# A change to a kernel

A Trainium2 kernel in Tile for eight cores. Each change is traced through the code before it is run; then its result is given, and at the end why.

## The inputs

From the reference program:

~~~python
D_MODEL = 1024
BATCH = 1
SEQ = 1024
DEPTH = 1
GRID_W = 64
CTX_LEN = 256
N_HEADS = 8
N_KV_HEADS = 2
HEAD_DIM = 128
Q_PER_KV = N_HEADS // N_KV_HEADS
ATTN_WIDTH = N_HEADS * HEAD_DIM
KV_WIDTH = N_KV_HEADS * HEAD_DIM
WINDOW = 128
BLOCK = 128
ROPE_THETA = 10000.0
D_RNN = D_MODEL
N_LRU_BLOCKS = 16
LRU_BLOCK = D_RNN // N_LRU_BLOCKS
LRU_C = 8.0
LRU_CONV_W = 4
LRU_CONV_LEFT = 2
N_DIRS = 2
D_FF = 3 * D_MODEL
FFN_CONV_W = 3
N_MOD = 6
EPS = 1e-6
NEG_INF = -1e30
IN_SPLITS = (D_RNN, D_RNN, ATTN_WIDTH, KV_WIDTH, KV_WIDTH, D_MODEL, D_MODEL)
D_IN = sum(IN_SPLITS)
kernel_name = 'hybrid_rglru_swa_convffn_prefix_dit'
_drawn_inputs = setup_float32
def setup_float32(seed: int = 0) -> dict:
    key = jax.random.key(0)
    ks = jax.random.split(key, 32)
    def nrm(k, shape, scale):
        return jax.random.normal(k, shape, jnp.float32) * scale
    u = jax.random.uniform(ks[14], (DEPTH, N_DIRS, D_RNN), jnp.float32, 0.9, 0.999)
    a0 = u ** (1.0 / LRU_C)
    return {
        'x': nrm(ks[0], (BATCH, SEQ, D_MODEL), 1.0),
        'c': nrm(ks[1], (BATCH, D_MODEL), 1.0),
        'ctx': nrm(ks[2], (BATCH, CTX_LEN, D_MODEL), 1.0),
        'c_ctx': nrm(ks[3], (D_MODEL,), 1.0),
        'w_mod': nrm(ks[4], (DEPTH, D_MODEL, N_MOD * D_MODEL), 0.5 * D_MODEL ** -0.5),
        'b_mod': nrm(ks[5], (DEPTH, N_MOD * D_MODEL), 0.02),
        'norm1_w': 1.0 + nrm(ks[6], (DEPTH, D_MODEL), 0.02),
        'w_in': nrm(ks[7], (DEPTH, D_MODEL, D_IN), D_MODEL ** -0.5),
        'lru_conv_w': nrm(ks[8], (DEPTH, LRU_CONV_W, D_RNN), LRU_CONV_W ** -0.5),
        'lru_conv_b': nrm(ks[9], (DEPTH, D_RNN), 0.02),
        'gate_a_w': nrm(ks[10], (DEPTH, N_DIRS, N_LRU_BLOCKS, LRU_BLOCK, LRU_BLOCK), LRU_BLOCK ** -0.5),
        'gate_a_b': nrm(ks[11], (DEPTH, N_DIRS, D_RNN), 0.02),
        'gate_x_w': nrm(ks[12], (DEPTH, N_DIRS, N_LRU_BLOCKS, LRU_BLOCK, LRU_BLOCK), LRU_BLOCK ** -0.5),
        'gate_x_b': nrm(ks[13], (DEPTH, N_DIRS, D_RNN), 0.02),
        'lru_lambda': jnp.log(a0) - jnp.log1p(-a0),
        'sink_logit': nrm(ks[15], (DEPTH, N_HEADS), 0.5),
        'w_o_rnn': nrm(ks[16], (DEPTH, D_RNN, D_MODEL), D_RNN ** -0.5),
        'w_o_attn': nrm(ks[17], (DEPTH, ATTN_WIDTH, D_MODEL), ATTN_WIDTH ** -0.5),
        'w_out': nrm(ks[18], (DEPTH, D_MODEL, D_MODEL), D_MODEL ** -0.5),
        'norm2_w': 1.0 + nrm(ks[19], (DEPTH, D_MODEL), 0.02),
        'w_up': nrm(ks[20], (DEPTH, D_MODEL, 2 * D_FF), D_MODEL ** -0.5),
        'ffn_conv_w': nrm(ks[21], (DEPTH, FFN_CONV_W, 2 * D_FF), FFN_CONV_W ** -0.5),
        'ffn_conv_b': nrm(ks[22], (DEPTH, 2 * D_FF), 0.02),
        'w_down': nrm(ks[23], (DEPTH, D_FF, D_MODEL), D_FF ** -0.5),
        'final_norm_w': 1.0 + nrm(ks[24], (D_MODEL,), 0.02),
    }
def setup_float32(seed=0):
    import zlib
    import numpy as np
    out = dict(_drawn_inputs(seed))
    spreads = {}
    factors = {'ctx': 2.918,
     'norm1_w': 6.571,
     'gate_a_b': 21.744,
     'gate_x_b': 8.0,
     'sink_logit': 8.0,
     'norm2_w': 8.0,
     'ffn_conv_b': 8.0,
     'final_norm_w': 8.028}
    for name, (base, spread) in spreads.items():
        noise = np.random.default_rng([zlib.crc32(name.encode()), seed]).standard_normal(out[name].shape)
        drawn = base * np.exp(spread * noise) if base else spread * noise
        out[name] = __import__('jax').numpy.asarray(drawn.astype(out[name].dtype))
    for name, factor in factors.items():
        out[name] = (out[name] * factor).astype(out[name].dtype)
    return out
def setup_inputs():
    return {k: jnp.asarray(v).astype(jnp.bfloat16) for k, v in setup_float32(0).items()}
~~~

## The kernel

This version passes the check below. Parts that the changes do not touch are left out, as marked.

~~~python
import numpy as np
import concourse.bass as bass
from concourse import mybir
from concourse.libnrt import PhysicalAddress, get_dma_mask_from_physical, logical_to_physical_core_id
BF = mybir.dt.bfloat16
F32 = mybir.dt.float32
OP = mybir.AluOpType
AF = mybir.ActivationFunctionType
AX = mybir.AxisListType
CORES = ("core_a", "core_b", "hbm")
GROUPS = [list(range(8))]
NEG = -1e30
EPS = 1e-6
def input_shard_spec():
    return {
        "x": (None, CORES, None),
        "ctx": (None, CORES, None),
        "c": (None, CORES),
        "c_ctx": (CORES,),
        "w_mod": (None, CORES, None),
        "lru_conv_w": (None, None, CORES),
        "lru_conv_b": (None, CORES),
# ... lines 23 to 29 left out
def _consts():
# ... lines 31 to 48 left out
    cs = np.zeros((2, 128, 64))
    for k, full in enumerate((cos, sin)):
        cs[k, 0:64, 0:16] = full[0:64, ::64]
        cs[k, 64:128] = full[64:128, 0:64]
    return np.concatenate([ident, perm, mprev, mnext, cs[0], cs[1], cos, sin], axis=1)
def _bc(ap, n):
    dims = [list(d) for d in ap.ap]
    return bass.AP(tensor=ap.tensor, offset=ap.offset, ap=[dims[0], [0, n]] + dims[1:])
def kernel(tc, ins, outs):
    nc = tc.nc
    from ml_dtypes import bfloat16
    cst_d = nc.inline_tensor(_consts().astype(bfloat16), name="cst")
    E = mybir.EngineType
    with (
        tc.sbuf_pool(name="base", bufs=1) as base,
        tc.psum_pool(name="ps", bufs=2) as ps,
        tc.manual_schedule(engines={E.PE, E.Activation, E.DVE, E.SP, E.Pool}),
    ):
        _body(tc, nc, ins, outs, cst_d, base, ps)
def _body(tc, nc, ins, outs, cst_d, base, ps):
    V, S, G, T = nc.vector, nc.scalar, nc.gpsimd, nc.tensor
    dma = nc.sync.dma_start
    sc_q = float(128 ** -0.5)
    SYNC = mybir.DependencyInfo(mybir.DependencyClass.Sync, mybir.DependencyReason.DATA)
    def after(d, inst):
        tc.add_manual_dep(d.ins, inst.ins.name, SYNC, reason="pace the load")
        return d
    def carve(ap):
        return ap.rearrange("p (a b) -> p a b", a=8)
    def mm(nm="mm"):
        return ps.tile([128, 512], F32, name=nm, tag="mm", bufs=4)
    def big(nm="S"):
        return ps.tile([128, 1024], F32, name=nm, tag="S", bufs=2)
    def send(cc, sem, d, s, **pat):
        inc = cc.remote_dma_broadcast_einops(d, s, remote_sem=cc.sems[sem], **pat)
        cc.wait_inc(cc.sems[sem], inc, acquire=[d])
    AG = dict(repeat="R p f -> S p R f")
    A2A = dict(rearrange="R p S f -> S p R f")
    cst = base.tile([128, 640], BF, name="cst_sb")
    rope = base.tile([128, 2, 1024], BF, name="rope")
# ... lines 89 to 91 left out
    csO = base.tile([128, 2, 128], BF, name="csO")
    hxT = base.tile([128, 8, 1280], BF, name="hxT")
    xg_ = base.tile([128, 10240], BF, name="xg", tag="xg")
    xg = xg_[:, 0:8192].rearrange("p (j r f) -> p j r f", j=4, r=8)
    xgc = xg_[:, 8192:10240].rearrange("p (r f) -> p r f", r=8)
    xo = base.tile([128, 1024], BF, name="xo")
    xoT = base.tile([128, 8, 128], BF, name="xoT")
    w5 = base.tile([128, 5, 8, 128], BF, name="w5", tag="w5")
    wkv = base.tile([128, 8, 512], BF, name="wkv")
    wor = base.tile([128, 8, 1024], BF, name="wor", tag="wor")
    woa = base.tile([128, 8, 1024], BF, name="woa", tag="woa")
    wup = base.tile([128, 8, 2, 384], BF, name="wup")
    wmod2 = base.tile([128, 4096], BF, name="wmod2")
    fnA = base.tile([128, 512], BF, name="fnA")
    prA = base.tile([128, 56], F32, name="prA")
    prB = base.tile([128, 11], F32, name="prB")
    prC = base.tile([128, 32], F32, name="prC")
    mod1 = base.tile([128, 16, 2], F32, name="mod1")
    mod2 = base.tile([128, 32], F32, name="mod2")
    s1 = base.tile([128, 8, 2], F32, name="s1")
    s2 = base.tile([128, 8], F32, name="s2")
    g1h = base.tile([128, 8], F32, name="g1h")
    onesb = base.tile([128, 128], BF, name="onesb")
    onec = base.tile([128, 1], F32, name="onec")
    epsc = base.tile([128, 1], F32, name="epsc")
    dum = base.tile([128, 1], F32, name="dum")
    sinkb = base.tile([128, 1], BF, name="sinkb")
    c1 = base.tile([128, 2], F32, name="c1")
    nc1 = base.tile([128, 2], F32, name="nc1")
    gb_h = base.tile([128, 4], F32, name="gb_h")
    cdiag = base.tile([128, 4, 128], BF, name="cdiag")
    gw = base.tile([128, 4, 128], BF, name="gw")
    sh2b = base.tile([128, 8], BF, name="sh2b")
    prowB = base.tile([11, 128], BF, name="prowB")
    prowC = base.tile([32, 128], BF, name="prowC")
    p2s = base.tile([128, 32], F32, name="p2s")
    p2g = base.tile([128, 8, 32], F32, name="p2g")
    sil = base.tile([128, 2], BF, name="sil")
    negB = base.tile([128, 6], F32, name="negB")
    bup = base.tile([128, 6], F32, name="bup")
    early_cm = tc.sbuf_pool(name="early", bufs=1)
    early = early_cm.__enter__()
    cc2 = early.tile([128, 2], BF, name="cc2")
    wmod1 = early.tile([128, 2048], BF, name="wmod1")
    cx = early.tile([32, 1024], BF, name="cx")
    prowA = early.tile([56, 128], BF, name="prowA")
    w_in = ins["w_in"]
    dma(out=xo[:], in_=ins["x"][0])
    S.dma_start(out=cc2[:, 0:1], in_=ins["c"][:, :].rearrange("a b -> b a"))
    S.dma_start(out=cc2[:, 1:2], in_=ins["c_ctx"][:].unsqueeze(1))
# ... lines 142 to 145 left out
    def load_w(slot, off):
        return dma(out=w5[:, slot], in_=w_in[0, :, bass.ds(off, 128)].rearrange("(k p) c -> p k c", p=128))
    load_w(0, pid * 128)
    dma(out=prowA[0:8, :], in_=ins["norm1_w"][0].rearrange("(k p) -> k p", p=128))
# ... lines 150 to 159 left out
    th = early.tile([128, 2], F32, name="th")
    junk = early.tile([128, 1024], BF, name="junk")
    junk2 = early.tile([32, 1024], BF, name="junk2")
    ssq = early.tile([128, 2], F32, name="ssq")
    rstd = early.tile([128, 2], F32, name="rstd")
    S.activation(dum[:], onec[:], AF.Exp)
    V.tensor_scalar(th[:], cc2[:], -80.0, None, OP.max)
    S.activation(th[:], th[:], AF.Exp, scale=-1.0)
    S.activation(dum[:], onec[:], AF.Sqrt)
    V.scalar_tensor_tensor(junk[:], xo[:], 1.0, xo[:], OP.mult, OP.mult, accum_out=ssq[:, 0:1])
    V.tensor_scalar(th[:], th[:], 1.0, None, OP.add)
    V.reciprocal(th[:], th[:])
    V.tensor_tensor(sil[:], th[:], cc2[:], OP.mult)
    S.activation(rstd[:, 0:1], ssq[:, 0:1], AF.Sqrt, scale=1.0 / 1024, bias=epsc[:])
    S.activation(junk2[:], cx[:], AF.Square, accum_out=ssq[0:32, 1:2])
    S.activation(rstd[0:32, 1:2], ssq[0:32, 1:2], AF.Sqrt, scale=1.0 / 1024, bias=epsc[0:32, :])
    pm1 = mm("pm1")
    for ct in range(16):
        T.matmul(pm1[:, 2 * ct:2 * ct + 2], wmod1[:, 128 * ct:128 * ct + 128], sil[:], start=True, stop=True)
    p1s = early.tile([128, 32], F32, name="p1s")
    p1g = early.tile([128, 8, 32], F32, name="p1g")
    dgx = early.tile([128, 128], BF, name="dgx")
    dgc = early.tile([32, 32], BF, name="dgc")
# ... lines 183 to 185 left out
    front = tc.collective(replica_groups=GROUPS, shared_outs=[p1g[:], xg_[:]], sems=6)
    cc = front.__enter__()
    send(cc, 0, p1g[:], p1s[:], **AG)
    xs = early.tile([128, 8, 128], BF, name="xs")
    xsc = early.tile([128, 8, 32], BF, name="xsc")
    for j in range(4):
# ... lines 192 to 198 left out
        else:
            S.copy(dst, p[:, 0:256])
    V.reciprocal(rstd[0:32, 1:2], rstd[0:32, 1:2])
    V.tensor_scalar(dgc[:], ident[0:32, 0:32], rstd[0:32, 1:2], None, OP.mult)
    pxc = big("pxc")
    for k in range(8):
        T.matmul(pxc[:, 32 * k:32 * k + 32], cx[:, 128 * k:128 * k + 128], dgc[:], start=True, stop=True)
    S.copy(xsc[:].rearrange("p k f -> p (k f)"), pxc[:, 0:256])
    def send_x(j):
        send(cc, 1 + j, xg[:, j], xs[:, 2 * j:2 * j + 2, :].rearrange("p k f -> p (k f)"), **AG)
    send_x(0)
    send_x(1)
    send(cc, 5, xgc, xsc[:].rearrange("p k f -> p (k f)"), **AG)
    send_x(2)
    send_x(3)
    front.__exit__(None, None, None)
    def spread_table(k):
        small = cst[:, 512 + 64 * k:576 + 64 * k]
        lo, hi = small[0:64, 0:16], small[64:128, :]
        G.tensor_copy(rope[0:64, k, :].rearrange("p (a b) -> p a b", a=16),
                      bass.AP(tensor=lo.tensor, offset=lo.offset, ap=[list(lo.ap[0]), [1, 16], [0, 64]]))
        G.tensor_copy(rope[64:128, k, :].rearrange("p (a b) -> p a b", a=16),
                      bass.AP(tensor=hi.tensor, offset=hi.offset, ap=[list(hi.ap[0]), [0, 16], [1, 64]]))
# ... lines 222 to 243 left out
    for h in range(2):
        dma(out=wup[:, :, h, :],
            in_=ins["w_up"][0, :, bass.ds(pid * 384 + 3072 * h, 384)].rearrange("(k p) c -> p k c", p=128))
    for h in range(2):
# ... lines 248 to 258 left out
    for k in range(8):
        T.transpose(pxb[:, 128 * k:128 * k + 128], xo[:, 128 * k:128 * k + 128], ident)
    S.copy(xoT[:].rearrange("p k q -> p (k q)"), pxb)
    ptB = mm("ptB")
    T.transpose(ptB[:].bitcast(BF)[:, 0:11], prowB[:, :], ident[0:11, 0:11])
# ... lines 264 to 267 left out
    def mod_x(k):
        j, kk = k // 2, k % 2
        V.tensor_scalar(hxT[:, k, 0:1024].rearrange("p (r t) -> p r t", r=8), xg[:, j, :, 128 * kk:128 * kk + 128],
                        s1[:, k, 0:1], mod1[:, k, 0:1], OP.mult, OP.add)
        for c_ in range(2):
            T.matmul(prx[:, 512 * c_:512 * c_ + 512], w5[:, 0, k, :], hxT[:, k, 512 * c_:512 * c_ + 512],
                     start=(k == 0), stop=(k == 7))
    def mod_c(k, on_act=False):
        dst, src = hxT[:, k, 1024:1280].rearrange("p (r t) -> p r t", r=8), xgc[:, :, 32 * k:32 * k + 32]
        if on_act:
            S.activation(dst, src, AF.Identity, scale=s1[:, k, 1:2], bias=mod1[:, k, 1:2])
        else:
            V.tensor_scalar(dst, src, s1[:, k, 1:2], mod1[:, k, 1:2], OP.mult, OP.add)
        T.matmul(prc[:, 0:256], w5[:, 0, k, :], hxT[:, k, 1024:1280], start=(k == 0), stop=(k == 7))
# ... lines 282 to 286 left out
    t_a = early.tile([128, 2], F32, name="t_a")
    t_b = early.tile([128, 2], F32, name="t_b")
    V.tensor_scalar(t_a[:], lam, -1.0, None, OP.mult)
    V.tensor_tensor(t_b[:], t_a[:], lam, OP.max)
    S.activation(t_b[:], t_b[:], AF.Exp, scale=-1.0)
    S.activation(t_b[:], t_b[:], AF.Ln, bias=onec[:])
    S.activation(dum[:], onec[:], AF.Gelu_apprx_tanh)
# ... lines 294 to 306 left out
    hso = base.tile([128, 8, 160], BF, name="hso")
    for k in range(8):
        G.tensor_scalar(hso[:, k, 0:128], xs[:, k, :], s1[:, k, 0:1], mod1[:, k, 0:1], OP.mult, OP.add)
        G.tensor_scalar(hso[:, k, 128:160], xsc[:, k, :], s1[:, k, 1:2], mod1[:, k, 1:2], OP.mult, OP.add)
    V.scalar_tensor_tensor(t_a[:], t_a[:], 0.0, t_b[:], OP.max, OP.add)
    V.tensor_scalar(c1[:], t_a[:], 4.0, None, OP.mult)
    V.tensor_scalar(nc1[:], t_a[:], -4.0, None, OP.mult)
    early_cm.__exit__(None, None, None)
    mid_cm = tc.sbuf_pool(name="mid", bufs=1, reuse_waits="tile")
    mid = mid_cm.__enter__()
    rxp = mid.tile([128, 1286], BF, name="rxp", tag="rxp")
    for lo, hi in ((0, 2), (258, 261), (1285, 1286)):
        V.memset(rxp[:, lo:hi], 0.0)
    V.tensor_copy(rxp[:, 2:258], prc[:, 0:256])
    V.tensor_copy(rxp[:, 261:773], prx[:, 0:512])
    S.copy(rxp[:, 773:1285], prx[:, 512:1024])
    CH = ((0, 512), (512, 512), (1024, 256))
    xc = mid.tile([128, 1536], BF, name="xc")
    qc = mid.tile([128, 1024], BF, name="qc")
    gl = mid.tile([128, 1024], BF, name="gl")
    qss = []
    def q_chunk(c_):
        if not qss:
            qss.append(mid.tile([128, 1286], BF, name="qs", tag="rxp"))
        qs = qss[0]
        sl = slice(512 * c_, 512 * c_ + 512)
        p = mm("pq")
        for k in range(8):
            T.matmul(p[:], w5[:, 1, k, :], hxT[:, k, sl], start=(k == 0), stop=(k == 7))
        V.tensor_tensor(qc[:, sl], p[:], cosT[:, sl], OP.mult)
        V.tensor_tensor(qs[:, sl], p[:], sinT[:, sl], OP.mult)
    def rg_chunk(c_):
        sl = slice(512 * c_, 512 * c_ + 512)
        p = mm("rg")
        for k in range(8):
            T.matmul(p[:], w5[:, 2, k, :], hxT[:, k, sl], start=(k == 0), stop=(k == 7))
        S.activation(gl[:, sl], p[:], AF.Gelu_apprx_tanh)
    def conv1d(lo, n):
        o = 0 if lo == 1024 else 259 + lo
        p = mm("cv")
        for k in range(4):
            T.matmul(p[:, 0:n], cdiag[:, k, :], rxp[:, o + k:o + k + n], start=(k == 0), stop=(k == 3))
        if lo == 1024:
            S.activation(xc[:, 0:256], p[:, 0:256], AF.Identity, bias=cvb)
            V.tensor_copy(xc[:, 1280:1536], xc[:, 0:256])
        else:
            V.tensor_scalar(xc[:, 256 + lo:256 + lo + n], p[:, 0:n], cvb, None, OP.add)
    rr = [None, None]
    ii = [None, None]
    aa = [None, None]
    tt = [None, None]
    ss = [None, None]
    def gate(d, g):
        xo_ = 256 * d
        if g == 0:
            rr[d] = dst = mid.tile([128, 1280], F32, name=f"r{d}", tag=f"r{d}")
        else:
            ii[d] = dst = mid.tile([128, 1280], BF, name=f"i{d}")
        pa, pb = big("gS"), mm("gm")
        for c_ in range(2):
            T.matmul(pa[:, 512 * c_:512 * c_ + 512], gw[:, 2 * d + g, :], xc[:, xo_ + 512 * c_:xo_ + 512 * c_ + 512],
                     start=True, stop=True)
        T.matmul(pb[:, 0:256], gw[:, 2 * d + g, :], xc[:, xo_ + 1024:xo_ + 1280], start=True, stop=True)
        bias = gb_h[:, 2 * d + g:2 * d + g + 1]
        S.activation(dst[:, 0:1024], pa[:], AF.Tanh, scale=0.5, bias=bias)
        S.activation(dst[:, 1024:1280], pb[:, 0:256], AF.Tanh, scale=0.5, bias=bias)
    def decay(d):
        aa[d] = mid.tile([128, 1280], F32, name=f"a{d}")
        tt[d] = mid.tile([128, 1280], BF, name=f"t{d}")
        S.activation(aa[d][:], rr[d][:], AF.Exp, scale=nc1[:, d:d + 1], bias=nc1[:, d:d + 1])
        S.activation(tt[d][:], rr[d][:], AF.Tanh, scale=c1[:, d:d + 1], bias=c1[:, d:d + 1])
    def inject_sq(d):
        ss[d] = mid.tile([128, 1280], BF, name=f"s{d}")
        V.tensor_tensor(ss[d][:], aa[d][:], aa[d][:], OP.mult)
    def inject(d):
        V.tensor_scalar(ss[d][:], ss[d][:], 1.0, None, OP.add)
        return V.tensor_tensor(ss[d][:], ss[d][:], tt[d][:], OP.mult)
    xis = [None, None]
    def gated_mult(d):
        xis[d] = mid.tile([128, 1280], BF, name=f"xi{d}", tag="xi")
        G.tensor_tensor(xis[d][:], ii[d][:], xc[:, 256 * d:256 * d + 1280], OP.mult)
    def gated_add(d):
        G.tensor_tensor(ii[d][:], xis[d][:], xc[:, 256 * d:256 * d + 1280], OP.add)
    def load_sq(w, nm, h):
        return dma(out=w[:, 4 * h:4 * h + 4, :],
                   in_=ins[nm][0, 512 * h:512 * h + 512, :].rearrange("(k p) c -> p k c", p=128))
    rg_chunk(0)
    conv1d(*CH[2])
    conv1d(*CH[0])
    conv1d(*CH[1])
    gate(0, 0)
    gate(0, 1)
    gated_mult(0)
    gated_add(0)
    rg_chunk(1)
    gate(1, 0)
    gate(1, 1)
    S.activation(dum[:], onec[:], AF.Exp)
    pkk, pvv = mm("pkk"), mm("pvv")
    for hd in range(2):
        for k in range(8):
# ... lines 408 to 415 left out
    kvt = mid.tile([128, 2, 320], BF, name="kvt")
    kc_ = mid.tile([128, 2, 2, 128], BF, name="kc_")
    V.tensor_copy(kvt[:, :, 0:160], pkk[:, 0:320].rearrange("p (h f) -> p h f", h=2))
    for hd in range(2):
        for a_ in range(2):
            V.tensor_tensor(kc_[:, a_, hd, :], kvt[:, hd, 0:128], csO[:, a_, :], OP.mult)
    pk = mm("pk")
    for hd in range(2):
        T.matmul(pk[:, 128 * hd:128 * hd + 128], ident, kc_[:, 0, hd, :], start=True, stop=False)
        T.matmul(pk[:, 128 * hd:128 * hd + 128], perm, kc_[:, 1, hd, :], start=False, stop=True)
    V.tensor_copy(kvt[:, :, 160:288], pvv[:, 0:256].rearrange("p (h f) -> p h f", h=2))
    V.tensor_copy(kvt[:, :, 288:320], pvv[:, 256:320].rearrange("p (h f) -> p h f", h=2))
    V.tensor_copy(kvt[:, :, 0:128], pk[:, 0:256].rearrange("p (a b) -> p a b", a=2))
    kvs = mid.tile([128, 8, 320], BF, name="kvs", tag="kvs")
    for hd in range(2):
        ekv = V.tensor_copy(kvs[:, 4 * hd:4 * hd + 4, :], _bc(kvt[:, hd, :], 4))
    kvr = mid.tile([128, 8, 320], BF, name="kvr")
    land = base.tile([128, 8, 512], BF, name="land", tag="wkv")
    land = land[:].rearrange("p a b -> p (a b)")
    gabT = land[:, 0:2048].rearrange("p (s g f) -> p s g f", s=8, g=2)
    yrT = carve(land[:, 2048:3072])
    yaT = carve(land[:, 3072:4096])
    middle = tc.collective(replica_groups=GROUPS, shared_outs=[kvr[:], p2g[:], land], sems=5)
    cc = middle.__enter__()
    send(cc, 0, kvr[:], kvs[:], **A2A)
    after(dma(out=wmod2[:], in_=ins["w_mod"][0, :, 2048:6144]), ekv)
    load_sq(wor, "w_o_rnn", 0)
    decay(0)
    gated_mult(1)
    gated_add(1)
    inject_sq(0)
    inject(0)
    decay(1)
    qT = mid.tile([128, 1024], BF, name="qT")
    vct = mid.tile([128, 8, 32], BF, name="vct")
    q_chunk(0)
    V.tensor_copy(vct[:], kvr[:, :, 288:320])
    inject_sq(1)
    q_chunk(1)
    inject(1)
    load_sq(wor, "w_o_rnn", 1)
    vv = mid.tile([128, 2, 128], BF, name="vv")
    def q_rope(c_):
        sl = slice(512 * c_, 512 * c_ + 512)
        p = mm("qr")
        T.matmul(p[:], ident, qc[:, sl], start=True, stop=False)
        T.matmul(p[:], perm, qss[0][:, sl], start=False, stop=True)
        S.activation(qT[:, sl], p[:], AF.Copy, scale=sc_q)
    def v_tokens():
        pv = mm("pv")
        pvb = pv[:].bitcast(BF)
        for t in range(2):
            T.transpose(pvb[:, 128 * t:128 * t + 128], vct[:, 4 * t:4 * t + 4, :].rearrange("p a b -> p (a b)"), ident)
        S.copy(vv[:].rearrange("p a b -> p (a b)"), pvb[:, 0:256])
    load_sq(woa, "w_o_attn", 0)
    wout_ = base.tile([128, 10240], BF, name="wout", tag="xg")
    wout = wout_[:, 0:8192].rearrange("p (k c) -> p k c", k=8)
    gg = [None, None]
    hs = []
    ww = []
    def weigh(d, eng):
        gg[d] = mid.tile([128, 1280], BF, name=f"g{d}", tag=f"s{d}")
        eng.tensor_tensor(gg[d][:], ii[d][:], ww[d][:], OP.mult)
    def scan(d, half):
        g_ = gg[d]
        if half == 0:
            hs.append(mid.tile([128, 1280], BF, name=f"h{d}", tag=f"i{d}"))
        h = hs[d]
        sl = slice(640 * half, 640 * half + 640) if d == 0 else slice(1279 - 640 * half, 639 if half == 0 else None, -1)
        init = 0.0 if half == 0 else (h[:, 639:640] if d == 0 else h[:, 640:641])
        V.tensor_tensor_scan(h[:, sl], aa[d][:, sl], g_[:, sl], init, OP.mult, OP.add)
    def rnn_out():
        yr = mid.tile([128, 1024], BF, name="yr")
        G.tensor_tensor(yr[:], hs[0][:, 256:1280], hs[1][:, 0:1024], OP.add)
        ey_ = G.tensor_tensor(yr[:], yr[:], gl[:], OP.mult)
        send(cc, 2, yrT, yr[:].rearrange("p (s f) -> p s f", s=8), **A2A)
        return ey_
    ya = mid.tile([128, 1280], BF, name="ya", tag="s0")
    gab = mid.tile([128, 1280], F32, name="gab", tag="r0")[:].bitcast(BF)[:, 0:2048].rearrange("p (s g f) -> p s g f", s=8, g=2)
    st_ = {}
    def blocks(b):
        return [x for x in (b - 1, b, b + 1) if 0 <= x < 8]
    def scores(b):
        blks = blocks(b)
        nl = 128 * len(blks)
        lo = 512 - nl
        sp = big("sp")
        q = qT[:, 128 * b:128 * b + 128]
        masks = ([(lo, mprev)] if b > 0 else []) + ([(384, mnext)] if b < 7 else [])
        T.matmul(sp[:, lo:512], q, kvr[:, blks[0]:blks[-1] + 1, 0:128], start=True, stop=False)
        for mi, (mo, mk) in enumerate(masks):
            T.matmul(sp[:, mo:mo + 128], ident, mk, start=False, stop=(mi == len(masks) - 1))
        T.matmul(sp[:, 512:768], q, kvr[:, :, 128:160], start=True, stop=True)
        T.matmul(sp[:, 768:769], onesb[0:1, :], sinkb[0:1, :], start=True, stop=True)
        nm = mid.tile([128, 1], F32, name="nm", bufs=3)
        den = mid.tile([128, 1], F32, name="den", bufs=3)
        P = mid.tile([128, 642], BF, name="P", bufs=3)
        n = 769 - lo
        V.tensor_reduce(nm[:], sp[:, lo:769], AX.X, OP.max, negate=True)
        S.activation(P[:, 0:n], sp[:, lo:769], AF.Exp, bias=nm[:], accum_out=den[:])
        st_[b] = [P, den, n - 1, None]
    def normalise(b):
        P, den, n, _ = st_[b]
        V.reciprocal(den[:], den[:])
        V.tensor_scalar(P[:, 0:n], P[:, 0:n], den[:], None, OP.mult)
    def transposes(b):
        P, den, n, _ = st_[b]
        pt_ = mm("pT")
        pt = pt_[:].bitcast(BF)
        for x in range(n // 128):
            T.transpose(pt[:, 128 * x:128 * x + 128], P[:, 128 * x:128 * x + 128], ident)
        PT = mid.tile([128, 640], BF, name="PT", bufs=2)
        if b in (3, 5, 7):
            V.tensor_copy(PT[:, 0:n], pt[:, 0:n])
        else:
            S.copy(PT[:, 0:n], pt[:, 0:n])
        st_[b][3] = PT
    def output(b, col=None):
        P, den, n, PT = st_.pop(b)
        po = mm("po")
        tiles = blocks(b) + [8, 9]
        for x, tl in enumerate(tiles):
            T.matmul(po[:, 0:128], kvr[:, tl, 160:288] if tl < 8 else vv[:, tl - 8, :], PT[:, 128 * x:128 * x + 128], start=(x == 0), stop=(x == len(tiles) - 1))
        if col is not None:
            h, c_ = col // 3, col % 3
            for k in range(8):
                T.matmul(po[:, 128:129], wup[:, k, h, 128 * c_:128 * c_ + 128], sh2b[:, k:k + 1], start=(k == 0), stop=(k == 7))
        e = S.copy(ya[:, 128 * b:128 * b + 128], po[:, 0:128])
        if col is not None:
            S.activation(negB[:, col:col + 1], po[:, 128:129], AF.Copy, scale=-1.0)
        return e
    gps = {}
    def gate_mm(i, ks=range(8)):
        gi, c_ = i // 2, i % 2
        if 0 in ks:
            gps[i] = mm("ga")
        p = gps[i]
        for k in ks:
            T.matmul(p[:], w5[:, 3 + gi, k, :], hxT[:, k, 512 * c_:512 * c_ + 512], start=(k == 0), stop=(k == 7))
    def gate_act(i):
        gi, c_ = i // 2, i % 2
        S.activation(gab[:, 4 * c_:4 * c_ + 4, gi, :], gps[i][:].rearrange("p (s f) -> p s f", s=4), AF.Tanh, scale=0.5)
    def merge_part(p, w, src, gq, c_, o=None):
        ct = 4 * gq + c_
        o = 128 * c_ if o is None else o
        for k in range(8):
            T.matmul(p[:, o:o + 128], w[:, k, 128 * ct:128 * ct + 128], src[:, k, :], start=(k == 0), stop=(k == 7))
    sh2, g2 = mod2[:, 8:16], mod2[:, 24:32]
    def conv_params():
        pc = mm("pc")
        pcb = pc[:].bitcast(BF)
        T.transpose(pcb[:, 0:32], prowC[:, :], ident[0:32, 0:32])
        V.tensor_copy(prC[:], pcb[:, 0:32])
    def up_shift():
        taps = prC[:, 0:18].rearrange("p (h w c) -> p h w c", h=2, w=3)
        bq = bup[:].rearrange("p (h c) -> p h c", h=2)
        G.tensor_tensor(bq, taps[:, :, 0, :], taps[:, :, 1, :], OP.add)
        G.tensor_tensor(bq, bq, taps[:, :, 2, :], OP.add)
        G.tensor_tensor(bup[:], bup[:], negB[:], OP.mult)
        G.tensor_tensor(bup[:], prC[:, 18:24], bup[:], OP.subtract)
    def root(d):
        w_ = mid.tile([128, 1280], BF, name=f"w{d}", tag=f"t{d}")
        S.activation(w_[:], ss[d][:], AF.Sqrt, scale=0.25)
        ww.append(w_)
    def mod_partial():
        pm2 = mm("pm2")
        for ct in range(32):
            T.matmul(pm2[:, ct:ct + 1], wmod2[:, 128 * ct:128 * ct + 128], sil[:, 0:1], start=True, stop=True)
        ep = V.tensor_copy(p2s[:], pm2[:, 0:32])
        send(cc, 1, p2g[:], p2s[:], **AG)
        after(load_sq(woa, "w_o_attn", 1), ep)
        for h in range(2):
            load_sq(wout, "w_out", h)
    def mod_total():
        G.tensor_tensor(p2g[:, 0:4, :], p2g[:, 0:4, :], p2g[:, 4:8, :], OP.add)
        G.tensor_tensor(p2g[:, 0:2, :], p2g[:, 0:2, :], p2g[:, 2:4, :], OP.add)
        G.tensor_tensor(mod2[:], p2g[:, 0, :], p2g[:, 1, :], OP.add)
        G.tensor_tensor(mod2[:], mod2[:], bmod[:, 16:48], OP.add)
        G.tensor_copy(sh2b[:], sh2)
        G.tensor_scalar(g1h[:], mod2[:, 0:8], 0.5, None, OP.mult)
        G.tensor_scalar(s2[:], mod2[:, 16:24], 1.0, None, OP.add)
        G.tensor_tensor(s2[:], s2[:], n2w, OP.mult)
    gate_mm(0)
    gate_act(0)
    S.activation(dum[:], onec[:], AF.Sqrt)
    root(0)
    q_rope(0)
    gate_mm(1)
    root(1)
    S.activation(dum[:], onec[:], AF.Exp)
    scores(0)
    scores(1)
    q_rope(1)
    gate_act(1)
    weigh(0, V)
    weigh(1, G)
    scan(0, 0)
    normalise(0)
    scores(2)
    gate_mm(2)
    v_tokens()
    conv_params()
    transposes(0)
    gate_act(2)
    mod_partial()
    scan(0, 1)
    normalise(1)
    scores(3)
    transposes(1)
    gate_mm(3, range(3))
    output(0)
    scan(1, 0)
    normalise(2)
    scores(4)
    gate_mm(3, range(3, 6))
    transposes(2)
    output(1)
    scan(1, 1)
    mod_total()
    ey = rnn_out()
    normalise(3)
    gate_mm(3, range(6, 8))
    scores(5)
    gate_act(3)
    transposes(3)
    output(2, 0)
    normalise(4)
    scores(6)
    transposes(4)
    output(3, 1)
    normalise(5)
    scores(7)
    transposes(5)
    output(4, 2)
    send(cc, 3, gabT.rearrange("p s g f -> p s (g f)"), gab.rearrange("p s g f -> p s (g f)"), **A2A)
    normalise(6)
    transposes(6)
    output(5, 3)
    normalise(7)
    transposes(7)
    output(6, 4)
    ey = output(7, 5)
    pRs = [mm("mg"), mm("mg")]
    for gq in range(2):
        for c_ in range(4):
            merge_part(pRs[gq], wor, yrT, gq, c_)
    send(cc, 4, yaT, carve(ya[:, 0:1024]), **A2A)
    up_shift()
    middle.__exit__(None, None, None)
    w_down = ins["w_down"][0].rearrange("(r c p) d -> c p r d", r=8, c=3)
    wd = [base.tile([128, 8, 1024], BF, name="wd0", tag="wor")]
    def load_wd(c, h):
        return dma(out=wd[c][:, 4 * h:4 * h + 4, :], in_=w_down[c][:, 4 * h:4 * h + 4, :])
    after(load_wd(0, 0), ey)
    m12 = mid.tile([128, 8, 320], BF, name="m12", tag="kvs")
    m12 = m12[:].rearrange("p a b -> p (a b)")
    m1 = m12[:, 0:1024].rearrange("p (a b) -> p a b", a=8)
    m2 = m12[:, 1024:2048].rearrange("p (a b) -> p a b", a=8)
    def merge_gate(dst, gi, p, o, c0, n):
        sl = slice(c0, c0 + n)
        return V.scalar_tensor_tensor(dst[:, sl, :], gabT[:, sl, gi, :], 1.0,
                                      p[:, o:o + 128 * n].rearrange("p (s f) -> p s f", s=n), OP.add, OP.mult)
    for gq in range(2):
        merge_gate(m1, 0, pRs[gq], 0, 4 * gq, 4)
    for c0, n in ((0, 4), (4, 2), (6, 2)):
        p = mm("mg")
        for c_ in range(n):
            merge_part(p, woa, yaT, 0, c0 + c_, o=128 * c_)
        em = merge_gate(m2, 1, p, 0, c0, n)
        V.tensor_tensor(m1[:, c0:c0 + n, :], m1[:, c0:c0 + n, :], m2[:, c0:c0 + n, :], OP.add)
    fn_src = bass.AP(tensor=ins["final_norm_w"], offset=0, ap=[[512, 2], [0, 64], [1, 512]])
    after(dma(out=fnA[:], in_=fn_src), em)
    x2T = base.tile([128, 8, 128], F32, name="x2T")
    x2q = carve(mid.tile([128, 1280], BF, name="x2q", tag="t1")[:, 0:1024])
    S.activation(dum[:], onec[:], AF.Sqrt)
    psq = big("psq")
    h2 = carve(mid.tile([128, 1280], BF, name="h2", tag="t0")[:, 0:1024])
    h2g_ = base.tile([128, 8, 1280], BF, name="h2g", tag="hxT")
    h2g = h2g_[:].rearrange("p k t -> p (k t)")[:, 0:8192].rearrange("p (k t) -> p k t", k=8)
    rs2 = mid.tile([128, 128], F32, name="rs2")
    rsg = base.tile([128, 4096], BF, name="rsg", tag="wmod2")[:, 0:2048].bitcast(F32)
    def square_sum(ct):
        T.matmul(psq[:, 0:128], onesb[:], x2q[:, ct, :], start=(ct == 0), stop=(ct == 7))
    with tc.collective(replica_groups=GROUPS, shared_outs=[h2g, rsg], sems=5) as cc:
        pws = [mm("wo") for _ in range(2)]
        def wo_mm(ct, ks):
            for k in ks:
                T.matmul(pws[ct][:, 0:128], wout[:, k, 128 * ct:128 * ct + 128], m1[:, k, :], start=(k == 0), stop=(k == 7))
        wo_mm(0, range(6))
        wo_mm(1, range(6))
        for ct in range(8):
# ... lines 707 to 712 left out
            V.scalar_tensor_tensor(x2T[:, ct, :], p[:, 0:128], g1h[:, ct:ct + 1], xoT[:, ct, :], OP.mult, OP.add)
            S.activation(h2[:, ct, :], x2T[:, ct, :], AF.Copy, scale=s2[:, ct:ct + 1])
            V.tensor_tensor(x2q[:, ct, :], x2T[:, ct, :], x2T[:, ct, :], OP.mult)
            if ct > 1:
                square_sum(ct - 2)
            if ct % 2 == 1:
                j = ct // 2
                send(cc, j, h2g[:, 2 * j:2 * j + 2, :].rearrange("p k (r t) -> p k r t", r=8), h2[:, 2 * j:2 * j + 2, :],
                     repeat="R p k t -> S p k R t")
        square_sum(6)
        square_sum(7)
        S.activation(rs2[:], psq[:, 0:128], AF.Sqrt, scale=1.0 / 1024, bias=epsc[:])
        erec = V.reciprocal(rs2[:], rs2[:])
        send(cc, 4, carve(rsg), rs2[:], **AG)
    S.activation(dum[:], onec[:], AF.Gelu_apprx_tanh)
    mid_cm.__exit__(None, None, None)
    late_cm = tc.sbuf_pool(name="late", bufs=1, reuse_waits="tile")
    late = late_cm.__enter__()
    hh = late.tile([128, 3, 1024], BF, name="hh")
    wd.append(base.tile([128, 8, 1024], BF, name="wd1", tag="woa"))
    wd.append(base.tile([128, 10240], BF, name="wd2", tag="xg")[:, 0:8192].rearrange("p (k c) -> p k c", k=8))
    hhT = base.tile([128, 5, 8, 128], BF, name="hhT", tag="w5")
    og_t = late.tile([128, 8192], BF, name="og")
    og = og_t[:]
    tail = tc.collective(replica_groups=GROUPS, shared_outs=[hhT[:], og_t[:]], sems=5)
    cc = tail.__enter__()
    def exchange(c):
        send(cc, c, hhT[:, c], hh[:, c, :].rearrange("p (s t) -> p s t", s=8), **A2A)
    def up(unit, chunks, ks):
        c_, h = unit
        for k in ks:
            for tk in range(2):
                T.matmul(chunks[tk], wup[:, k, h, 128 * c_:128 * c_ + 128], h2g[:, k, 512 * tk:512 * tk + 512],
                         start=(k == 0), stop=(k == 7))
    def taps_of(unit):
        c_, h = unit
        w = [prC[:, 9 * h + 3 * i + c_:9 * h + 3 * i + c_ + 1] for i in range(3)]
        return w, bup[:, 3 * h + c_:3 * h + c_ + 1], negB[:, 3 * h + c_:3 * h + c_ + 1]
    def scaled(unit):
        t_ = late.tile([128, 1026], F32, name="t_", bufs=3)
        nb_ = taps_of(unit)[2]
        V.tensor_copy(t_[:, 0:1026:1025], bass.AP(tensor=nb_.tensor, offset=nb_.offset, ap=[list(nb_.ap[0]), [0, 2]]))
        return t_
    tts = {}
    def rescale(n_, part_):
        if n_ not in tts:
            tts[n_] = scaled(seq[n_])
            us[n_] = late.tile([128, 1024], F32, name="u", bufs=4)
        t_, u = tts[n_], us[n_]
        w, bc, _ = taps_of(seq[n_])
        lo, n, p = part_
        e = V.tensor_tensor(t_[:, lo + 1:lo + n + 1], p, rsg[:, lo:lo + n], OP.mult)
        S.activation(u[:, lo:lo + n], t_[:, lo + 1:lo + n + 1], AF.Identity, scale=w[1], bias=bc)
        return e
    us = {}
    def tap(n_, i, lo, hi):
        t_, u = tts[n_], us[n_]
        w = taps_of(seq[n_])[0]
        V.scalar_tensor_tensor(u[:, lo:hi], t_[:, lo + i:hi + i], w[i], u[:, lo:hi], OP.mult, OP.add)
    def side_tap(n_):
        t_, u = tts[n_], us[n_]
        w = taps_of(seq[n_])[0]
        u2 = late.tile([128, 1024], F32, name="u2", bufs=2)
        S.activation(u2[:], t_[:, 2:1026], AF.Copy, scale=w[2])
        G.tensor_tensor(u[:], u[:], u2[:], OP.add)
    gas = {}
    def gelu(n_, lo=0, hi=1024):
        if lo == 0:
            gas[n_] = late.tile([128, 1024], BF, name="ga", bufs=2)
        S.activation(gas[n_][:, lo:hi], us[n_][:, lo:hi], AF.Gelu_apprx_tanh)
    def wide_unit():
        p = big("pu")
        return [p[:, 0:512], p[:, 512:1024]], [(0, 1024, p[:])]
    def split_unit():
        pa, pb = mm("pua"), mm("pub")
        return [pa[:], pb[:]], [(0, 512, pa[:]), (512, 512, pb[:])]
    def up_half(n_, tk):
        c_, h = seq[n_]
        for k in range(8):
            T.matmul(units[n_][0][tk], wup[:, k, h, 128 * c_:128 * c_ + 128], h2g[:, k, 512 * tk:512 * tk + 512],
                     start=(k == 0), stop=(k == 7))
    seq = [(0, 0), (0, 1), (1, 0), (1, 1), (2, 0), (2, 1)]
# ... lines 795 to 826 left out
    MID = 511
# ... lines 828 to 848 left out
    PIECES = ((0, 64), (64, 64))
# ... lines 850 to 852 left out
    def piece(t, off, n):
        return t[:, 64 * off:64 * (off + n)].rearrange("p (s f) -> p s f", s=8)
    def down(c, pi, dts=range(8)):
        off, n = PIECES[pi]
        for d0, nd, a_ in acc[pi]:
            for dt in range(d0, d0 + nd):
                if dt not in dts:
                    continue
                o = n * (dt - d0)
                for r in range(8):
                    T.matmul(a_[:, o:o + n], wd[c][:, r, 128 * dt:128 * dt + 128], hhT[:, c, r, off:off + n],
                             start=(c == 0 and r == 0 and dt == d0), stop=(c == 2 and r == 7 and dt == d0 + nd - 1))
    x3s, sqs, pms, fss, ots = {}, {}, {}, {}, {}
    def residual(pi, grp):
        off, n = PIECES[pi]
        if grp == 0:
            x3s[pi] = late.tile([128, 8, n], BF, name=f"x3_{off}")
            sqs[pi] = late.tile([128, 8, 128 // n, n], BF, name=f"sq_{off}")
        x3, sq = x3s[pi], sqs[pi]
        d0, nd, a_ = acc[pi][grp]
        ds_ = slice(d0, d0 + nd)
        y3_ = late.tile([128, 4, n], F32, name="y3", bufs=2)
        y3 = y3_[:, 0:nd]
# ... lines 876 to 882 left out
    def stats(pi):
# ... lines 884 to 892 left out
        pms[pi] = pm = late.tile([128, 8 * n], F32, name="pm")
# ... lines 894 to 897 left out
        fss[pi] = fs = late.tile([128, 1], F32, name=f"fs_{off}")
        S.activation(fs[:], pf[:, 0:1], AF.Sqrt, scale=1.0 / 1024, bias=epsc[:])
    def deliver(cc, pi):
        off, n = PIECES[pi]
        w = 8 * n
        fs = fss[pi]
        ots[pi] = ot = late.tile([128, w], BF, name=f"ot_{off}")
# ... lines 905 to 907 left out
        for arm in tc.SwitchCoreId([mybir.EngineType.Pool]):
# ... lines 909 to 912 left out
            if me != 0:
                cc.remote_dma(og_[:, me, :], ot[:], remote_sem=cc.sems[3 + pi], pid=dst.pnc, routing_id=dst.rid,
                              dma_engine_mask=mask)
            if me == 0:
                count = 0
                for r in range(1, 8):
                    src = PhysicalAddress.from_phys(logical_to_physical_core_id(root + r, arm.node_id_4),
                                                    node_id=arm.node_id_4)
                    count += bin(get_dma_mask_from_physical(src.phys, dst.phys)).count("1")
                cc.wait_inc(cc.sems[3 + pi], count, acquire=[og_])
    down(0, 0)
    down(0, 1)
# ... lines 925 to 929 left out
    stats(0)
    deliver(cc, 0)
    for grp, (d0, nd, _) in enumerate(acc[1]):
        down(2, 1, range(d0, d0 + nd))
        residual(1, grp)
    stats(1)
    deliver(cc, 1)
    tail.__exit__(None, None, None)
    with tc.If(pid == 0):
        o4 = outs[0][0].rearrange("(r q) d -> q r d", q=128)
        def store(pi, own):
            off, n = PIECES[pi]
            w = 8 * n
            for g in range(128 // n):
                dst = o4[off:off + n, :, w * g:w * g + w]
                if own:
                    dma(out=dst[:, 0, :], in_=ots[pi][n * g:n * g + n, :])
                else:
                    dma(out=dst[:, 1:8, :], in_=piece(og, off, n)[n * g:n * g + n, 1:8, :])
# ... lines 949 to 954 left out
~~~

## The check

Each version is built for the chip and then run in the instruction-level simulator with its race detector on. The run must end, and the outputs must be finite and agree with the reference within bounds. A version can fail by a data race, a semaphore race, a deadlock, NaN or inf, wrong values, a read of memory that it has not written, or a refusal by the build. The simulator fills memory that was never written with NaN and refuses most reads of bytes that still belong to an earlier tile. Tile gives a tile its slot at its first write; tiles of one tag take their slots in the order in which the code first writes them, while other ready work may be reordered; a deadlock over slots is found when the kernel is built.

## Change 1, to the kernel above

~~~diff
--- before.py
+++ after.py
@@ -333,6 +333,10 @@
         p = mm("pq")
         for k in range(8):
             T.matmul(p[:], w5[:, 1, k, :], hxT[:, k, sl], start=(k == 0), stop=(k == 7))
+        return p
+    def q_trig(c_, p):
+        qs = qss[0]
+        sl = slice(512 * c_, 512 * c_ + 512)
         V.tensor_tensor(qc[:, sl], p[:], cosT[:, sl], OP.mult)
         V.tensor_tensor(qs[:, sl], p[:], sinT[:, sl], OP.mult)
     def rg_chunk(c_):
@@ -377,7 +381,7 @@
         S.activation(tt[d][:], rr[d][:], AF.Tanh, scale=c1[:, d:d + 1], bias=c1[:, d:d + 1])
     def inject_sq(d):
         ss[d] = mid.tile([128, 1280], BF, name=f"s{d}")
-        V.tensor_tensor(ss[d][:], aa[d][:], aa[d][:], OP.mult)
+        (V, G)[d].tensor_tensor(ss[d][:], aa[d][:], aa[d][:], OP.mult)
     def inject(d):
         V.tensor_scalar(ss[d][:], ss[d][:], 1.0, None, OP.add)
         return V.tensor_tensor(ss[d][:], ss[d][:], tt[d][:], OP.mult)
@@ -440,19 +444,18 @@
     send(cc, 0, kvr[:], kvs[:], **A2A)
     after(dma(out=wmod2[:], in_=ins["w_mod"][0, :, 2048:6144]), ekv)
     load_sq(wor, "w_o_rnn", 0)
+    qT = mid.tile([128, 1024], BF, name="qT")
+    vct = mid.tile([128, 8, 32], BF, name="vct")
     decay(0)
     gated_mult(1)
-    gated_add(1)
     inject_sq(0)
+    q_trig(0, q_chunk(0))
     inject(0)
     decay(1)
-    qT = mid.tile([128, 1024], BF, name="qT")
-    vct = mid.tile([128, 8, 32], BF, name="vct")
-    q_chunk(0)
+    pq1 = q_chunk(1)
+    inject_sq(1)
+    gated_add(1)
     V.tensor_copy(vct[:], kvr[:, :, 288:320])
-    inject_sq(1)
-    q_chunk(1)
-    inject(1)
     load_sq(wor, "w_o_rnn", 1)
     vv = mid.tile([128, 2, 128], BF, name="vv")
     def q_rope(c_):
@@ -490,7 +493,7 @@
         ey_ = G.tensor_tensor(yr[:], yr[:], gl[:], OP.mult)
         send(cc, 2, yrT, yr[:].rearrange("p (s f) -> p s f", s=8), **A2A)
         return ey_
-    ya = mid.tile([128, 1280], BF, name="ya", tag="s0")
+    ya = mid.tile([128, 8, 320], BF, name="ya", tag="kvs")[:].rearrange("p a b -> p (a b)")
     gab = mid.tile([128, 1280], F32, name="gab", tag="r0")[:].bitcast(BF)[:, 0:2048].rearrange("p (s g f) -> p s g f", s=8, g=2)
     st_ = {}
     def blocks(b):
@@ -525,25 +528,23 @@
         for x in range(n // 128):
             T.transpose(pt[:, 128 * x:128 * x + 128], P[:, 128 * x:128 * x + 128], ident)
         PT = mid.tile([128, 640], BF, name="PT", bufs=2)
-        if b in (3, 5, 7):
+        if b in (0, 1, 3, 5, 7):
             V.tensor_copy(PT[:, 0:n], pt[:, 0:n])
         else:
             S.copy(PT[:, 0:n], pt[:, 0:n])
         st_[b][3] = PT
-    def output(b, col=None):
+    def output(b, cols=()):
         P, den, n, PT = st_.pop(b)
         po = mm("po")
         tiles = blocks(b) + [8, 9]
         for x, tl in enumerate(tiles):
             T.matmul(po[:, 0:128], kvr[:, tl, 160:288] if tl < 8 else vv[:, tl - 8, :], PT[:, 128 * x:128 * x + 128], start=(x == 0), stop=(x == len(tiles) - 1))
-        if col is not None:
+        for j, col in enumerate(cols):
             h, c_ = col // 3, col % 3
             for k in range(8):
-                T.matmul(po[:, 128:129], wup[:, k, h, 128 * c_:128 * c_ + 128], sh2b[:, k:k + 1], start=(k == 0), stop=(k == 7))
-        e = S.copy(ya[:, 128 * b:128 * b + 128], po[:, 0:128])
-        if col is not None:
-            S.activation(negB[:, col:col + 1], po[:, 128:129], AF.Copy, scale=-1.0)
-        return e
+                T.matmul(po[:, 128 + j:129 + j], wup[:, k, h, 128 * c_:128 * c_ + 128], sh2b[:, k:k + 1], start=(k == 0), stop=(k == 7))
+            S.activation(negB[:, col:col + 1], po[:, 128 + j:129 + j], AF.Copy, scale=-1.0)
+        return S.copy(ya[:, 128 * b:128 * b + 128], po[:, 0:128])
     gps = {}
     def gate_mm(i, ks=range(8)):
         gi, c_ = i // 2, i % 2
@@ -596,79 +597,79 @@
         G.tensor_scalar(s2[:], mod2[:, 16:24], 1.0, None, OP.add)
         G.tensor_tensor(s2[:], s2[:], n2w, OP.mult)
     gate_mm(0)
+    q_rope(0)
+    scores(0)
+    scores(1)
+    q_trig(1, pq1)
+    v_tokens()
+    gate_mm(1)
+    conv_params()
     gate_act(0)
     S.activation(dum[:], onec[:], AF.Sqrt)
+    normalise(0)
+    normalise(1)
+    transposes(0)
+    inject(1)
+    output(0)
     root(0)
-    q_rope(0)
-    gate_mm(1)
+    transposes(1)
     root(1)
     S.activation(dum[:], onec[:], AF.Exp)
-    scores(0)
-    scores(1)
+    output(1)
+    scores(2)
+    weigh(0, V)
+    mod_partial()
+    scores(3)
+    gate_act(1)
+    scan(0, 0)
     q_rope(1)
-    gate_act(1)
-    weigh(0, V)
-    weigh(1, G)
-    scan(0, 0)
-    normalise(0)
-    scores(2)
+    normalise(2)
+    transposes(2)
     gate_mm(2)
-    v_tokens()
-    conv_params()
-    transposes(0)
+    mod_total()
+    scan(0, 1)
+    scores(4)
+    output(2, (0,))
+    normalise(3)
+    weigh(1, V)
+    transposes(3)
     gate_act(2)
-    mod_partial()
-    scan(0, 1)
-    normalise(1)
-    scores(3)
-    transposes(1)
-    gate_mm(3, range(3))
-    output(0)
+    scores(5)
+    gate_mm(3, range(4))
     scan(1, 0)
-    normalise(2)
-    scores(4)
-    gate_mm(3, range(3, 6))
-    transposes(2)
-    output(1)
+    output(3, (1,))
+    normalise(4)
+    transposes(4)
+    scores(6)
+    gate_mm(3, range(4, 8))
     scan(1, 1)
-    mod_total()
     ey = rnn_out()
-    normalise(3)
-    gate_mm(3, range(6, 8))
-    scores(5)
-    gate_act(3)
-    transposes(3)
-    output(2, 0)
-    normalise(4)
-    scores(6)
-    transposes(4)
-    output(3, 1)
+    output(4, (2,))
     normalise(5)
     scores(7)
     transposes(5)
-    output(4, 2)
+    gate_act(3)
     send(cc, 3, gabT.rearrange("p s g f -> p s (g f)"), gab.rearrange("p s g f -> p s (g f)"), **A2A)
+    output(5, (3,))
     normalise(6)
     transposes(6)
-    output(5, 3)
+    output(6, (4, 5))
     normalise(7)
     transposes(7)
-    output(6, 4)
-    ey = output(7, 5)
+    ey = output(7)
+    send(cc, 4, yaT, carve(ya[:, 0:1024]), **A2A)
+    up_shift()
     pRs = [mm("mg"), mm("mg")]
     for gq in range(2):
         for c_ in range(4):
             merge_part(pRs[gq], wor, yrT, gq, c_)
-    send(cc, 4, yaT, carve(ya[:, 0:1024]), **A2A)
-    up_shift()
     middle.__exit__(None, None, None)
     w_down = ins["w_down"][0].rearrange("(r c p) d -> c p r d", r=8, c=3)
     wd = [base.tile([128, 8, 1024], BF, name="wd0", tag="wor")]
     def load_wd(c, h):
         return dma(out=wd[c][:, 4 * h:4 * h + 4, :], in_=w_down[c][:, 4 * h:4 * h + 4, :])
     after(load_wd(0, 0), ey)
-    m12 = mid.tile([128, 8, 320], BF, name="m12", tag="kvs")
-    m12 = m12[:].rearrange("p a b -> p (a b)")
+    m12 = mid.tile([128, 1280], F32, name="m12", tag="r1")[:].bitcast(BF)
     m1 = m12[:, 0:1024].rearrange("p (a b) -> p a b", a=8)
     m2 = m12[:, 1024:2048].rearrange("p (a b) -> p a b", a=8)
     def merge_gate(dst, gi, p, o, c0, n):
~~~

### Trace

1. Hunks in order.
 - `q_chunk` returns its "mm" tile; new `q_trig(c_, p)` writes `qc` and `qs` (tag "rxp").
 - `inject_sq(1)` moves from V to G.
 - The opening of the middle collective is reordered: `q_trig(0, …)` before `inject(0)`, `pq1` held open, `gated_add(1)` after `inject_sq(1)`, `inject(1)` removed here.
 - `ya` moves from tag "s0" to "kvs".
 - `transposes` copies on V for b = 0 and 1 too.
 - `output` takes a tuple and uses PSUM columns 128 + j.
 - The attention, scan and gate sequence is rewritten; send 4 and `up_shift` precede the `pRs` merges.
 - `m12` moves from "kvs" to "r1".

2. New names. `q_trig` reads `qss[0]`; is it filled first? `q_trig(0, q_chunk(0))` evaluates `q_chunk(0)` first, and that runs `qss.append`. `qs` is first written by `q_trig(0)`, after all three `conv1d` calls, the last readers of `rxp`. `qT` and `vct` are only declared earlier; slots come at first write. `pq1` is bound before `q_trig(1, pq1)`. Closed.

3. `inject_sq(1)` on G: operands `aa[1]` (F32) and `ss[1]` (BF) are both SBUF, so the Trainium skill's PSUM ban for GpSimd is not met. All start at partition 0. `aa[1]` comes from `decay(1)` on ACT, emitted before. On Pool the order is `gated_mult(1)`, `inject_sq(1)`, `gated_add(1)`. `xis[1]` reuses "xi" after `gated_add(0)`, long before. No instruction that `decay(1)` needs sits behind these Pool operations. Closed.

4. The RNN chain. `inject(1)` is emitted after `transposes(0)`, and `root(1)` after that. `root(1)` writes w1 in tag "t1", held by `tt[1]`, whose last reader is `inject(1)`: emitted before. `weigh(0, V)` follows `root(0)`; g0 takes "s0" after `root(0)` has read `ss[0]`. `weigh(1, V)` follows `root(1)` and `gated_add(1)`. h0 takes "i0" after `weigh(0)`, h1 takes "i1" after `weigh(1)`. The scans run (0,0), (0,1), (1,0), (1,1), then `rnn_out`. Every `init` column comes from the earlier half. Closed.

5. Scores and queries. Blocks 0 to 3 read `qT` columns 0 to 511, written by `q_rope(0)`, which needs only `q_trig(0)`. Block 4 reads 512 to 639; `q_rope(1)` stands after `scores(3)` and before `scores(4)`, and `q_trig(1, pq1)` is earlier still. `vv` is written by `v_tokens` before `output(0)`. P has 3 slots: `scores(3)` comes when P0 and P1 have been transposed; `scores(4)` when P2 has too; `scores(5)` after `transposes(3)`. Each PT is consumed by its output before the second following transpose. All eight b values appear in each of the four functions. Closed.

6. PSUM "mm", four banks: can the held tiles choke it? At the first crowding, `pq1`, ga0, qr and pv make four. `q_trig(1)` frees `pq1`, and `q_rope(0)`'s copy frees qr, before `gate_mm(1)` must have a slot. Then ga0 and ga1 are held while pc uses a third; `gate_act(0)` follows.

 With ga1 held: pc, pT0, po0, pT1, po1, pm2 pass before `gate_act(1)`. If slots were handed out in strict rotation, pT1 would need ga1's bank, released by `gate_act(1)`, which stands on ACT behind `output(1)`'s copy, which needs pT1: a cycle. Is the handout a rotation? Tile's scheduler takes slots from a free pool, so pT1 takes any released bank; pc, pT0 and po0 have readers that do not depend on pT1. At most ga1 plus two live neighbours are open there. First-write order per tag does not require release order.

 With ga3 held: po3, pT4, po4, pT5 pass before `gate_act(3)`. PT5 is copied on V, so even strict rotation would leave ACT free to reach `gate_act(3)`. ga2 is closed by `gate_act(2)` before `gate_mm(3, range(4))`, and ga1 by `gate_act(1)` before `gate_mm(2)`. The cycle is closed by the free pool, the rotation point leaving a small doubt.

7. V and ACT queues around blocks 0 and 1. V: both normalises, PT0, `inject(1)`, PT1. `inject(1)` waits for Pool's `inject_sq(1)`, which waits only for `decay(1)` and, at most, the arrival of send 0, already issued by every core. ACT: `gate_act(0)`, `output(0)`, `root(0)`, `root(1)`, `output(1)`. PE: `transposes(0)`, `output(0)`, `transposes(1)`, `output(1)`. Following each edge leads only backward in the listing. No cycle.

8. `output(6, (4, 5))`. Columns 128 and 129 of one bank. For j = 0: eight matmuls, then an ACT read of column 128; for j = 1 PE begins with `start=True`. The Trainium skill says that `first_mm` clears the bank's bits, not its data, so `po[:, 0:128]` and column 128 keep finished values, and no later matmul accumulates on them. PE writing while ACT reads the same bank would collide; Tile serialises a same-bank pair of two engines within a tensor. Columns 0 to 5 of `negB` are covered by (0), (1), (2), (3), (4, 5). `sh2b` is written in `mod_total`, emitted before `output(2, (0,))`; `mod_partial` with send 1 precedes `mod_total`. `up_shift` comes after `output(6)` and after `conv_params`. Closed.

9. `gab` in "r0": first write `gate_act(0)`, last reader of `rr[0]` is `decay(0)`. All four `gate_act` calls precede send 3. Sends keep the order 0, 1, 2, 3, 4 with distinct semaphores, so the waits still match their increments. The `pRs` merges read `yrT` after send 2's acquire; moving them behind send 4 removes no wait.

10. `ya` in "kvs". The first write is `output(0)`'s copy; the earlier tile `kvs` is the source of `send(cc, 0, kvr[:], kvs[:], …)`. Does anything hold the write until that DMA has read? The wait in `send` is for arrivals into `kvr`, which does not prove that this core's outgoing reads ended. The hold must come from Tile's release of `kvs`, which depends on all accessors, the send being one. Tile generates these semaphores, DMA processors included. The lowering of the remote send is not printed, so some doubt stays. Shape [128, 8, 320] flattens to 2560 columns; 1024 are used.

11. `m12` in "r1": F32 [128, 1280], viewed as 2560 BF columns, 2048 used; `rr[1]` is last read by `decay(1)`. Same sizes as the earlier tiles, so SBUF does not grow. "s0" merely loses a user. The `after(load_wd(0, 0), ey)` edge takes the copy returned by `output(7)`.

12. Weighing: no certain fault appears. The riskiest new access is the `ya` write over `kvs` inside the open collective, closed by the tile release that counts the send as an accessor; next is the ga1 hold, closed by the free pool. Left-out parts of `residual`, `stats` and `deliver` use none of the altered names in their printed lines. The forecast is a pass.

Verdict before the run: it passes the check (chance of passing: 79 in 100).

### Result

The version passed the check.

## Why change 1 passed

A near version deadlocked:

~~~text
concourse.bass_interp.DeadlockException: Deadlock detected!
Tile ya_584 (needed by I-658, InstTensorCopy from kernel.py::547) is waiting for a slot of tag 's0' of pool 'mid' (bufs=1); all of that tag's slots are held by s0_547.
Tile qr_745 (needed by I-746, InstMatmult from kernel.py::464) is waiting for a slot of tag 'mm' of pool 'ps' (bufs=4); all of that tag's slots are held by ga_626, pm2_692, po_653, po_672.
If the tiles on a line above must be live at the same time, raise bufs= for their tag or give some of them another tag.
Core 0, ins I-660, InstActivation from kernel.py::579 deadlocked waiting for instruction I-658, InstTensorCopy from kernel.py::547 to start in instruction I-660
[cut]
~~~

From that version to this one:

~~~diff
--- before.py
+++ after.py
@@ -494,5 +494,5 @@
         send(cc, 2, yrT, yr[:].rearrange("p (s f) -> p s f", s=8), **A2A)
         return ey_
-    ya = mid.tile([128, 1280], BF, name="ya", tag="s0")
+    ya = mid.tile([128, 8, 320], BF, name="ya", tag="kvs")[:].rearrange("p a b -> p (a b)")
     gab = mid.tile([128, 1280], F32, name="gab", tag="r0")[:].bitcast(BF)[:, 0:2048].rearrange("p (s g f) -> p s g f", s=8, g=2)
     st_ = {}
@@ -670,6 +670,5 @@
         return dma(out=wd[c][:, 4 * h:4 * h + 4, :], in_=w_down[c][:, 4 * h:4 * h + 4, :])
     after(load_wd(0, 0), ey)
-    m12 = mid.tile([128, 8, 320], BF, name="m12", tag="kvs")
-    m12 = m12[:].rearrange("p a b -> p (a b)")
+    m12 = mid.tile([128, 1280], F32, name="m12", tag="r1")[:].bitcast(BF)
     m1 = m12[:, 0:1024].rearrange("p (a b) -> p a b", a=8)
     m2 = m12[:, 1024:2048].rearrange("p (a b) -> p a b", a=8)
~~~

The most fragile place is the slot that `ya` takes. Change 1 calls `output(0)` and `output(1)` before `weigh(1, V)`. In the near version `ya` has tag "s0". `weigh(0, V)` is also emitted later, and it reaches "s0" through its own tile `name=f"g{d}", tag=f"s{d}"`, with one slot.

Tiles of a tag are first written in code order, so `ya` comes before g0. It needs `s0` released. The last reader of `ss[0]` is `root(0)`, which the changed sequence emits after `output(0)`, on the same Scalar engine as the copy into `ya`. The copy waits for `root(0)`, queued behind it: a cycle. The message says this: `ya_584` waits for tag 's0', "held by s0_547". The 'mm' line, with `qr_745` short of a bank, is likely a consequence, since `po_653` and `po_672` await copies into `ya`.

In the passing version `ya` has `tag="kvs"`. The earlier holder, `kvs`, is read only by send 0, emitted before any output, so no later Scalar work is needed. `m12` moves to "r1", whose holder `rr[1]` is last read in `decay(1)`.

Before the change, `root(0)`, `weigh(0, V)` and both scans of direction 0, the last readers of g0, preceded `output(0)`, which protected "s0". The deciding rule is that of tile slots, from the check's text and the message.

On a chip. No chip run of this version is shown, and a pass in the simulator leaves that open.

The trace in hindsight. Step 10 decided it, asking what held "kvs" before `ya`; step 11 saw that "s0" loses a user but did not say why that mattered.

Step 6, "pc, pT0 and po0 have readers that do not depend on pT1": true, and its conclusion that the held bank does not choke "mm" is borne out by the build passing. Step 6's free-pool handout rests on a page, not on printed code.

Step 7, "Following each edge leads only backward in the listing": true here, yet it omits the slot edge from `ya`, the one that failed in the near version.

Step 4's "g0 takes "s0" after `root(0)` has read `ss[0]`" is right.

The pass settles the doubt about rotation, at the build, and the one about `kvs` as the send's source, in the simulator only. Step 6's "At most ga1 plus two live neighbours are open there" is not a bound that the code gives: the near version's message lists three tiles, `pm2_692`, `po_653` and `po_672`, open beside `ga_626`. The verdict does not need that count.

To carry over. When a change reorders the first writes of tiles sharing a one-slot tag, check for each tile that the previous holder's last reader is emitted before it and does not stand behind it on the same engine.
